# A change to a kernel

A Trainium2 kernel in raw Bass. Each change is traced through the code before it is run; then its result is given, and at the end why.

## The inputs

From the reference program:

~~~python
D_MODEL = 1024
BATCH = 1
SEQ = 1024
DEPTH = 1
CHUNK = 64
EPS = 1e-6
ATTN_HEADS = 16
ATTN_KV_HEADS = 4
Q_PER_KV = ATTN_HEADS // ATTN_KV_HEADS
HEAD_DIM = 64
ATTN_WIDTH = ATTN_HEADS * HEAD_DIM
KV_WIDTH = ATTN_KV_HEADS * HEAD_DIM
WINDOW = 128
WINDOW_CHUNKS = (WINDOW + CHUNK - 1) // CHUNK
BAND = WINDOW_CHUNKS * CHUNK
ROPE_THETA = 10000.0
SSD_EXPAND = 2
SSD_WIDTH = SSD_EXPAND * D_MODEL
SSD_HEAD_DIM = 64
SSD_HEADS = SSD_WIDTH // SSD_HEAD_DIM
SSD_GROUPS = 4
HEADS_PER_GROUP = SSD_HEADS // SSD_GROUPS
SSD_STATE = 128
CONV_WIDTH = 4
CONV_CHANNELS = SSD_WIDTH + 2 * SSD_GROUPS * SSD_STATE
IN_SIZES = (ATTN_WIDTH, KV_WIDTH, KV_WIDTH, ATTN_WIDTH, SSD_WIDTH, CONV_CHANNELS, SSD_HEADS, 2 * D_MODEL)
IN_WIDTH = 2 * ATTN_WIDTH + 2 * KV_WIDTH + SSD_WIDTH + CONV_CHANNELS + SSD_HEADS + 2 * D_MODEL
kernel_name = "hybrid_swa_sink_ssd_gated_merge"
_drawn_inputs = setup_inputs
def setup_inputs(seed: int = 0) -> dict:
    key = jax.random.key(seed)
    ks = jax.random.split(key, 20)
    f32 = jnp.float32
    x = jax.random.normal(ks[0], (BATCH, SEQ, D_MODEL), f32)
    norm_gain = 1.0 + 0.02 * jax.random.normal(ks[1], (DEPTH, D_MODEL), f32)
    w_in = jax.random.normal(ks[2], (DEPTH, D_MODEL, IN_WIDTH), f32) * D_MODEL ** -0.5
    b_gate = 0.02 * jax.random.normal(ks[3], (DEPTH, 2 * D_MODEL), f32)
    q_norm_gain = 1.0 + 0.02 * jax.random.normal(ks[4], (DEPTH, HEAD_DIM), f32)
    k_norm_gain = 1.0 + 0.02 * jax.random.normal(ks[5], (DEPTH, HEAD_DIM), f32)
    attn_sinks = 0.5 * jax.random.normal(ks[6], (DEPTH, ATTN_HEADS), f32)
    w_attn_proj = jax.random.normal(ks[7], (DEPTH, ATTN_WIDTH, D_MODEL), f32) * ATTN_WIDTH ** -0.5
    conv_w = jax.random.normal(ks[8], (DEPTH, CONV_WIDTH, CONV_CHANNELS), f32) * CONV_WIDTH ** -0.5
    conv_b = 0.02 * jax.random.normal(ks[9], (DEPTH, CONV_CHANNELS), f32)
    dt0 = jnp.exp(jax.random.uniform(ks[10], (DEPTH, SSD_HEADS), f32, np.log(1e-3), np.log(1e-1)))
    dt_bias = dt0 + jnp.log(-jnp.expm1(-dt0))
    a_log = jnp.log(jax.random.uniform(ks[11], (DEPTH, SSD_HEADS), f32, 1.0, 16.0))
    d_skip = 1.0 + 0.1 * jax.random.normal(ks[12], (DEPTH, SSD_HEADS), f32)
    ssd_norm_gain = 1.0 + 0.02 * jax.random.normal(ks[13], (DEPTH, SSD_WIDTH), f32)
    w_ssd_proj = jax.random.normal(ks[14], (DEPTH, SSD_WIDTH, D_MODEL), f32) * SSD_WIDTH ** -0.5
    w_out = jax.random.normal(ks[15], (DEPTH, D_MODEL, D_MODEL), f32) * D_MODEL ** -0.5
    return {"x": x, "norm_gain": norm_gain, "w_in": w_in, "b_gate": b_gate,
            "q_norm_gain": q_norm_gain, "k_norm_gain": k_norm_gain, "attn_sinks": attn_sinks,
            "w_attn_proj": w_attn_proj, "conv_w": conv_w, "conv_b": conv_b, "dt_bias": dt_bias,
            "a_log": a_log, "d_skip": d_skip, "ssd_norm_gain": ssd_norm_gain,
            "w_ssd_proj": w_ssd_proj, "w_out": w_out}
def setup_inputs(seed=0):
    import zlib
    import numpy as np
    out = dict(_drawn_inputs(seed))
    spreads = {}
    factors = {'norm_gain': 3.531,
     'b_gate': 8.0,
     'q_norm_gain': 8.0,
     'k_norm_gain': 8.0,
     'attn_sinks': 8.0,
     'conv_b': 14.408,
     'ssd_norm_gain': 29.4,
     'd_skip': 8.0}
    for name, (base, spread) in spreads.items():
        noise = np.random.default_rng([zlib.crc32(name.encode()), seed]).standard_normal(out[name].shape)
        drawn = base * np.exp(spread * noise) if base else spread * noise
        out[name] = __import__('jax').numpy.asarray(drawn.astype(out[name].dtype))
    for name, factor in factors.items():
        out[name] = (out[name] * factor).astype(out[name].dtype)
    return out
~~~

## The kernel

This version passes the check below. Parts that the changes do not touch are left out, as marked.

~~~python
import concourse.bass as bass
from concourse import mybir
from contextlib import ExitStack
import numpy as np
P = 128
T = 1024
DM = 1024
NT = T // P
NK = DM // P
HALF = T // 2
CH = 64
HD = 64
NH = 16
NKV = 4
GROUPS = 4
HG = 8
NHS = GROUPS * HG
V0, K0, Q0, X0U, Z0 = 1, 3, 5, 13, 37
PLAIN, UNITS = 45, 109
B2, B3 = 0, 32
# ... lines 21 to 37 left out
class Chain:
    def __init__(self, eng, sem):
        self.eng, self.sem, self.n = eng, sem, 0
    def link(self, ins):
        ins.then_inc(self.sem, 1)
        self.n = self.n + 1
        self.eng.wait_ge(self.sem, self.n)
    def loop(self, eng_loop, count, steps):
        base = self.n
        with eng_loop(0, count) as i:
            self.n = i * steps + base
# ... lines 49 to 54 stand in the diff
    ALU, ACT, AX = mybir.AluOpType, mybir.ActivationFunctionType, mybir.AxisListType
    ds = bass.ds
# ... lines 57 to 71 left out
    with root:
        def sbuf(name, shape, dt=f32):
            return root.enter_context(nc.sbuf_tensor("sb_" + name, shape, dt))
        def sems(*names):
            return [root.enter_context(nc.semaphore(n)) for n in names]
        cst = sbuf("cst", [P, BLOCK1_CONSTS])
        const_tiles = [(0, cst)]
        def C(name, lo=0, hi=None):
            b, e = CONST_AT[name]
            first, tile = const_tiles[b >= BLOCK1_CONSTS]
# ... lines 82 to 96 left out
        X0 = sbuf("X0", [P, 2, NK, T], f32r)
# ... lines 98 to 101 left out
        X1 = sbuf("X1", [P, 2, NK, T], f32r)
# ... lines 103 to 109 left out
        acc_all = acc[:, :, :].rearrange("p k t -> p (k t)")
        part_all = part[:, :, :].rearrange("p s t -> p (s t)")
        res_all = res[:, :, :].rearrange("p s t -> p (s t)")
        def carve(region, at, *shape):
            end = at + int(np.prod(shape))
            view = region[:, at:end]
            if len(shape) == 2:
                view = view.rearrange("p (a b) -> p a b", b=shape[1])
            elif len(shape) == 3:
                view = view.rearrange("p (a b c) -> p a b c", b=shape[1], c=shape[2])
            return view, end
        def flat(ap):
            return ap.rearrange("p a b -> p (a b)")
# ... lines 123 to 143 left out
        w_in = sems("w_in0", "w_in1")
        w_hi, w_lo, unit_done = sems("w_hi", "w_lo", "unit_done")
        p_hi, p_lo, prod = sems("p_hi", "p_lo", "prod")
        def load_w(sp, u, c, at):
            if u >= 2:
                sp.wait_ge(w_hi, at * c + (u - 1))
                sp.wait_ge(w_lo, at * c + (u - 1))
            src = a["w_units"][ds(at * c + (PLAIN + u), 1)] if c else a["w_units"][PLAIN + u:PLAIN + u + 1]
            sp.dma_start(raw_unit(u % 2), src.rearrange("a p c -> (a p) c")).then_inc(w_in[u % 2], 16)
# ... lines 153 to 189 left out
        (consts_in, block1_in, gain_in, rope_in, v_in1, v_hi, v_lo, dt_lo, x_sq, x_rt, xn_ready, xt_done, x_hi, x_lo,
         t_done, t_hi, t_lo, t_lo2, b12_copied, p1_copied, vd_done, v_copied, z_taken, dve_step) = sems(
            "consts_in", "block1_in", "gain_in", "rope_in", "v_in1", "v_hi", "v_lo", "dt_lo", "x_sq", "x_rt", "xn_ready", "xt_done", "x_hi", "x_lo",
            "t_done", "t_hi", "t_lo", "t_lo2", "b12_copied", "p1_copied", "vd_done", "v_copied", "z_taken", "dve_step")
        dt_dve, dt_act, dt_pe, csT_ready, cs_stored, pads_set, pads_in, sel_ready = sems(
# ... lines 195 to 198 left out
        (sum_done, u2_done, u3_done, c22_done, c21_done, c12_done, c11_taken) = sems(
            "sum_done", "u2_done", "u3_done", "c22_done", "c21_done", "c12_done", "c11_taken")
        (squared, act_a, act_b, swap_a, swap_b, dve_a, dve_b, k_rt, k_norm, ssq_done, ssq_copied,
         qst_rt, silu_done, b12_moved) = sems(
            "squared", "act_a", "act_b", "swap_a", "swap_b", "dve_a", "dve_b", "k_rt", "k_norm", "ssq_done", "ssq_copied",
            "qst_rt", "silu_done", "b12_moved")
        z_stored = sems("z_stored0", "z_stored1")
        v_stored = sems("v_stored0", "v_stored1")
        raw_in = sems("raw_in0", "raw_in1")
        x_in = sems("x_in0", "x_in1", "x_in23", "x_in45", "x_in67")
        stored = sems("stored0", "stored1")
# ... lines 210 to 245 left out
        def _(sp):
# ... lines 247 to 255 left out
            sp.dma_start(dtraw[:], a["w_units"][0].rearrange("p (k c) -> p k c", k=NK)[:, :, 0:NHS]).then_inc(v_in1, 16)
# ... lines 257 to 299 left out
        def _(pool):
# ... lines 301 to 306 left out
            def v_low(n, hi, lo, src):
                pool.wait_ge(v_hi, n + 1)
                nc.gpsimd.tensor_tensor(lo, src, hi.bitcast(f32), ALU.subtract).then_inc(v_lo, 1)
# ... lines 310 to 320 left out
            def product_low(n, idx):
                pool.wait_ge(p_hi, 7 * n + idx + 1)
                nc.gpsimd.tensor_tensor(ring(idx, 1), operand(n, order(n)[idx]), ring(idx, 0).bitcast(f32), ALU.subtract).then_inc(p_lo, 1)
            for q in range(4):
# ... lines 325 to 328 left out
                nc.gpsimd.tensor_tensor(t_block(1, q, 0, n), ttmp[q % 2][:, 0:n], t_block(0, q, 0, n).bitcast(f32), ALU.subtract).then_inc(t_lo, 1)
# ... lines 330 to 335 left out
        def _(act):
# ... lines 337 to 341 left out
            def x_high(n):
                act.wait_ge(xt_done, n + 1)
                nc.scalar.activation(x_block(0, n), x_banks(n).rearrange("p b (k t) -> p b k t", t=P), ACT.Copy).then_inc(x_hi, 1)
            def b12_copy(q):
# ... lines 346 to 349 left out
                nc.scalar.activation(ttmp[q % 2][:, 3].rearrange("p k t -> p (k t)"), x_banks(2 * q + 1)[:, 0, :], ACT.Copy).then_inc(b12_copied, 1)
            def t_high(q):
                act.wait_ge(t_done, q + 1)
                nc.scalar.activation(t_block(0, q), ttmp[q % 2][:], ACT.Copy).then_inc(t_hi, 1)
            def v_copy(n):
# ... lines 355 to 358 left out
                nc.scalar.activation(vst[:, n % 2, :], F[:, n % 2, 0:2 * P], ACT.Copy).then_inc(v_copied, 1)
                act.wait_ge(v_copied, n + 1)
                act.dma_start(v_d[CH + i * P:CH + (i + 1) * P, :], vst[:, n % 2, :]).then_inc(v_stored[n % 2], 16)
            def split(n, idx):
# ... lines 363 to 371 left out
                nc.scalar.activation(ring(idx, 0), operand(n, order(n)[idx]), ACT.Copy).then_inc(p_hi, 1)
# ... lines 373 to 381 left out
            def v_high(u):
                act.wait_ge(v_in1, 32)
                nc.scalar.activation(vw[:, 0, :, u * P:(u + 1) * P], raw_unit(u).rearrange("p (k c) -> p k c", k=NK),
                                     ACT.Copy).then_inc(v_hi, 1)
            for n in range(NT):
# ... lines 387 to 389 left out
                if n == 1:
                    v_high(1)
                    nc.scalar.activation(vw[:, 0, :, 2 * P:VD], dtraw[:], ACT.Copy).then_inc(v_hi, 1)
# ... lines 393 to 410 left out
            def free_raw_a(n):
# ... lines 412 to 416 left out
                else:
                    act.wait_ge(z_stored[0], 16 * (m + 1))
            def p1_copy(n):
# ... lines 420 to 425 left out
                nc.scalar.activation(u2[:], F[:, 0, :], ACT.Copy).then_inc(p1_copied, 1)
            def c11(n):
# ... lines 428 to 440 left out
                elif kind == "x":
                    nc.scalar.activation(raw[:, 0, 0:HALF], F[:, 0, :], ACT.Copy).then_inc(c11_taken, 1)
# ... lines 443 to 465 left out
            def post_a(n):
                kind, m = kinds[n], before_pair(kinds[n], n)
                act.wait_ge(c12_done, n + 1)
                if kind in ("k", "q"):
                    count = (m if kind == "k" else m + 1) * 2 + 2
# ... lines 471 to 496 left out
            for n in range(NPAIR):
# ... lines 498 to 523 left out
                if n == 2:
                    act.wait_ge(dt_pe, KSS_DONE)
                    act.wait_ge(dve_a, 1)
                    for u in range(2):
                        nc.scalar.activation(krms[:, u, :], flat(M[:, 2 * u:2 * u + 2, :]), ACT.Sqrt, bias=eps[:], scale=1.0 / HD).then_inc(k_rt, 1)
# ... lines 529 to 531 left out
                if n == 1:
                    act.wait_ge(dt_pe, CST_DONE)
                    nc.scalar.activation(csT[:, :], M[0:NHS, 2:4, :].rearrange("p b c -> p (b c)"), ACT.Copy).then_inc(csT_ready, 1)
                    act.wait_ge(csT_ready, 1)
                    act.dma_start(cs_d[:, :], csT[:, :]).then_inc(cs_stored, 16)
                if n == 7:
                    act.wait_ge(ssq_done, 8)
                    nc.scalar.activation(ssq_sb[:], M[:, 0, :], ACT.Copy).then_inc(ssq_copied, 1)
# ... lines 540 to 555 left out
        def _(dve):
            ch = Chain(dve, dve_step)
            ch.link(nc.vector.memset(eps[:], EPS))
            def x_low(n):
# ... lines 560 to 562 left out
                nc.vector.tensor_tensor(x_block(1, n), x_banks(n).rearrange("p b (k t) -> p b k t", t=P),
                                        x_block(0, n).bitcast(f32), ALU.subtract).then_inc(x_lo, 1)
            def combine_x(q):
# ... lines 566 to 572 left out
                nc.vector.tensor_tensor(tmp(1), A[:, 1, :], tmp(2), ALU.subtract).then_inc(t_done, 1)
# ... lines 574 to 576 left out
            def sums123(n):
# ... lines 578 to 583 left out
                nc.vector.tensor_tensor(sums[:, 1, :], sums[:, 0, :], raw_w(n, 0, 0), ALU.subtract).then_inc(sum_done, 1)
            def sum4(n):
                dve.wait_ge(p_lo, 7 * n + 2)
                dve.wait_ge(sum_done, 3 * n + 2)
                nc.vector.tensor_tensor(sums[:, 1, :], raw_w(n, 0, 1), sums[:, 1, :], ALU.subtract).then_inc(sum_done, 1)
            dve.wait_ge(gain_in, 16)
            for n in range(NT):
# ... lines 591 to 594 left out
                if n == 2:
                    dve.wait_ge(v_hi, 3)
                    nc.vector.tensor_tensor(vw[:, 1, :, 2 * P:VD], dtraw[:], vw[:, 0, :, 2 * P:VD].bitcast(f32),
                                            ALU.subtract).then_inc(dt_lo, 1)
# ... lines 599 to 612 left out
            nc.vector.tensor_tensor(t_block(1, 3, 2, 4), ttmp[1][:, 2:4], t_block(0, 3, 2, 4).bitcast(f32), ALU.subtract).then_inc(t_lo2, 1)
# ... lines 614 to 619 left out
            def free_raw_b(n):
                if n and kinds[n - 1] == "z":
                    dve.wait_ge(z_stored[1], 16 * (before_pair("z", n - 1) + 1))
# ... lines 623 to 634 left out
            def take_c12(n):
                dve.wait_ge(prod, 7 * n + 7)
                if n and kinds[n - 1] == "z":
                    dve.wait_ge(z_stored[0], 16 * (before_pair("z", n - 1) + 1))
                nc.vector.tensor_tensor(raw[:, 0, HALF:T], u2[:], F[:, 3, :], ALU.add).then_inc(c12_done, 1)
            def rope_first(u, count, k, n):
# ... lines 641 to 647 left out
                else:
                    dve.wait_ge(stored[u], 16 * (count - 1))
                nc.vector.tensor_tensor(res[:, u, :], raw[:, u, :], cos[:], ALU.mult)
            def rope_rest(u, count, k):
                dve.wait_ge((swap_a, swap_b)[u], 64 * count)
                if not k:
                    dve.wait_ge((dve_b, dve_a)[u], count - u)
                to = gqs[:, u, :] if k else conv_acc(1)
                ch.link(nc.vector.tensor_tensor(to, gqs[:, u, :], sin[:], ALU.mult))
                nc.vector.tensor_tensor(res[:, u, :], res[:, u, :], to, ALU.subtract).then_inc((dve_a, dve_b)[u], 1)
            def tap(unit, k):
                return C("conv_w")[:, 4 * unit + k:4 * unit + k + 1]
            def conv(m, u, back, n):
# ... lines 661 to 663 left out
                ins = nc.vector.scalar_tensor_tensor(to[:, back:], raw[:, u, 0:T - back], tap(2 * m + u, 3 - back), to[:, back:], ALU.mult, ALU.add)
# ... lines 665 to 678 left out
            dve.sem_inc(dt_dve, 1)
# ... lines 680 to 695 left out
            nc.vector.tensor_tensor(d0, dt_sb, neg_a[:].unsqueeze(1).to_broadcast([P, NT, NHS]), ALU.mult).then_inc(dt_dve, 1)
            for n in range(1, NPAIR):
# ... lines 698 to 711 left out
                elif kind in ("k", "q"):
                    k = kind == "k"
                    count = 1 if k else m + 2
                    take_c12(n - 1)
                    if k:
# ... lines 717 to 720 left out
                        nc.vector.tensor_tensor(t5, d0, cs_sb, ALU.subtract).then_inc(dt_dve, 1)
# ... lines 722 to 756 left out
        def _(pe):
# ... lines 758 to 810 left out
            def square_sums(i):
                pe.wait_ge(squared, 2 * (i + 2))
                pe.wait_ge(c11_taken, i + 4)
                for s in range(2):
                    n = 2 * i + s
                    first = 28 - (8 * (n // 4) + n % 4)
# ... lines 817 to 821 left out
            for n in range(8):
# ... lines 823 to 836 left out
                if n == 0:
# ... lines 838 to 840 left out
                    nc.tensor.matmul(M[:, 1, 0:NT * NHS], C("ones"), dA, start=True, stop=True).then_inc(dt_pe, 1)
# ... lines 842 to 870 left out
        assert w <= (NK - 1) * T
        pT, w = carve(X1_low, (NK - 1) * T, 2, 4, P)
        pT_heads = pT.rearrange("p n (a u) m -> p n u a m", u=2)
        ytmp, _ = carve(X1_low, (NK - 1) * T, 2, 512)
        dec, w = carve(X1_high, 0, 2, HG, P)
        xdt, w = carve(X1_high, w, GROUPS, 512)
        xdd, w = carve(X1_high, w, GROUPS, 512)
# ... lines 878 to 886 stand in the diff
        y_off = (O[:, 1, :], Tb[:, 1, :])
        (sc_done, xr_done, pt_done, pv_done, brt_done, cb_done, yd_done, yg_done, st_done) = sems(
            "sc_done", "xr_done", "pt_done", "pv_done", "brt_done", "cb_done", "yd_done", "yg_done", "st_done")
        (step2, negm_ready, sinkm_ready, norm_ready, xdt_ready, cbm_ready, wT_ready, y_taken,
         state_ready, yout_ready, ncs_ready, seg_ready) = sems(
            "step2", "negm_ready", "sinkm_ready", "norm_ready", "xdt_ready", "cbm_ready", "wT_ready",
            "y_taken", "state_ready", "yout_ready", "ncs_ready", "seg_ready")
        (probs_ready, sinke_ready, pT_ready, brow_ready, oT_ready, dec_ready, half_taken) = sems(
            "probs_ready", "sinke_ready", "pT_ready", "brow_ready", "oT_ready", "dec_ready", "half_taken")
# ... lines 896 to 901 stand in the diff
                                (y_taken, 1), (yout_ready, 1), (oT_ready, 2), (o_stored, 16), (y_stored, 16)):
                sp.sem_inc(sem, credit)
# ... lines 904 to 910 left out
            def load_bc(j, at_j):
                sp.wait_ge(yg_done, j * 4 + 1)
                sp.dma_start(bc[:], x_d[16:24, :, ds(at_j, P)].rearrange("n p t -> p n t")).then_inc(bc_in, 16)
            def tile_loads(j, at_j, first):
# ... lines 915 to 923 left out
                if first:
                    sp.wait_ge(prod, 7 * (NPAIR - 1) + 5)
# ... lines 926 to 938 stand in the diff
                    sp.dma_start(ecsb[HD * h:HD * h + HD],
                                 ecs_d.rearrange("(n u) t -> u n t", u=2)[h, :, ds(at_j, P)].partition_broadcast(HD)).then_inc(ecs_in, 16)
                for n in range(3, 6):
                    load_w(sp, B2 + n, 4, j)
            tile_loads(0, 0, True)
            with nc.sync.Fori(1, NT) as j:
                tile_loads(j, sp.snap(j * P), False)
        @block.tensor
        def _(pe):
            pe.wait_ge(c11_taken, NPAIR)
# ... lines 949 to 955 stand in the diff
                    to = (S, O)[r0 // 2]
# ... lines 957 to 963 left out
                def transpose4(bank, src, done):
                    for c in range(4):
                        last = nc.tensor.transpose(bank[:, c * P:(c + 1) * P], src(c), C("ident"))
                    last.then_inc(done, 1)
# ... lines 968 to 979 left out
                        last.then_inc(pv_done, 1)
# ... lines 981 to 987 stand in the diff
                def diag(g):
# ... lines 989 to 994 left out
                def off(g):
# ... lines 996 to 998 left out
                    last.then_inc(yg_done, 1)
                def new_state(g):
                    pe.wait_ge(xdd_ready, at(4, g + 1))
                    nc.tensor.matmul(S[:, g % 2, :], brow[:, g, :], xdd[:, g, :], start=True, stop=True).then_inc(st_done, 1)
# ... lines 1003 to 1011 left out
                pe.wait_ge(state_ready, at(4, 1))
# ... lines 1013 to 1042 left out
                diag(0)
                diag(1)
# ... lines 1045 to 1054 stand in the diff
                diag(2)
# ... lines 1056 to 1064 stand in the diff
            ch = Chain(dve, step2)
# ... lines 1066 to 1072 stand in the diff
                    return ap[:, ds(j, 1), lo:lo + n].rearrange("p a h -> p (a h)").unsqueeze(2).to_broadcast([P, n, width])
                def maxima(r):
                    bank = (S, O)[r // 2][:, r % 2, :].rearrange("p (c m) -> p c m", c=4)
                    ch.link(nc.vector.tensor_scalar(bank[0:CH, :, 0:CH], bank[0:CH, :, 0:CH],
                                                    C("pad_mask")[0:CH, ds(j, 1)], None, ALU.add))
                    h4 = slice(4 * r, 4 * r + 4)
                    ch.link(nc.vector.tensor_reduce(stat[:, 0, h4], bank, AX.X, ALU.max))
                    ch.link(nc.vector.scalar_tensor_tensor(stat[:, 1, h4], stat[:, 0, h4], -1.0,
# ... lines 1081 to 1110 left out
                def y_take(g):
                    to = flat(yo[:, 4 * g:4 * g + 4, :])
                    nc.vector.tensor_tensor(to, to, y_diag[g % 2], ALU.add)
                    nc.vector.tensor_tensor(ytmp[:, g % 2, :], y_off[g % 2], flat(ecsb[:, 4 * g:4 * g + 4, :]), ALU.mult).then_inc(y_taken, 1)
# ... lines 1115 to 1117 left out
                def add_state(g):
                    dve.wait_ge(st_done, at(4, g + 1))
                    dve.wait_ge(sdec_ready, at(4, g + 1))
                    nc.vector.tensor_tensor(state[:, g, :], state[:, g, :], S[:, g % 2, :], ALU.add).then_inc(state_ready, 1)
# ... lines 1122 to 1149 left out
                dve.wait_ge(xd_ready, at(4, 5))
                dve.wait_ge(ecs_in, at(32, 32))
# ... lines 1152 to 1159 stand in the diff
                y_out(1)
                y_out(0)
                dve.wait_ge(yg_done, at(4, 5))
# ... lines 1163 to 1170 stand in the diff
        @block.scalar
# ... lines 1172 to 1178 stand in the diff
                    act.wait_ge(negm_ready, at(4, r + 1))
                    for c in range(4):
                        h = 4 * r + c
                        last = nc.scalar.activation(probs[:, r, c, :], (S, O)[r // 2][:, r % 2, c * P:(c + 1) * P], ACT.Exp,
# ... lines 1183 to 1189 left out
                def probs_out(r):
                    act.wait_ge(pt_done, at(4, r + 1))
                    nc.scalar.activation(flat(pT[:, r % 2]), Tb[:, r % 2, :], ACT.Copy).then_inc(pT_ready, 1)
# ... lines 1193 to 1198 left out
                def take_half(h):
                    n, p = h // 2, (h // 2) % 2
                    act.wait_ge(unit_done, at(8, 2 * B2 + h + 1))
                    if h % 2 == 0:
                        act.wait_ge(stored[p], at(32, 16 * (n // 2) + BLOCK1_STORES))
                    nc.scalar.activation(res[:, p, (h % 2) * HALF:(h % 2 + 1) * HALF], F2[:, h % 2, :], ACT.Copy).then_inc(half_taken, 1)
                def unit_out(n):
                    p = n % 2
                    high(act, B2 + n + 2, 4, j)
                    act.wait_ge(half_taken, at(8, 2 * n + 4))
                    to = z_d[ds(j * 2 + (8 + n), 1)] if n < 2 else g_d[ds(j * 2 + (n - 2), 1)]
                    act.dma_start(to, res[:, p, :]).then_inc(stored[p], 16)
# ... lines 1211 to 1213 left out
                take_half(0)
# ... lines 1215 to 1217 left out
                take_half(1)
# ... lines 1219 to 1226 stand in the diff
                act.wait_ge(pv_done, at(2, 2))
# ... lines 1228 to 1230 left out
                take_half(3)
                unit_out(1)
                take_half(4)
# ... lines 1234 to 1236 left out
                take_half(5)
                unit_out(2)
# ... lines 1239 to 1254 stand in the diff
                    return ap[:, ds(j, 1), lo:lo + n].rearrange("p a h -> p (a h)").unsqueeze(2).to_broadcast([P, n, HD])
                def x_dd(g):
                    pool.wait_ge(xdt_ready, at(4, g + 1))
                    nc.gpsimd.tensor_tensor(xdd[:, g, :].rearrange("p (h d) -> p h d", d=HD),
                                            xdt[:, g, :].rearrange("p (h d) -> p h d", d=HD),
                                            per_head(de_sb, HG * g, HG), ALU.mult).then_inc(xdd_ready, 1)
                def decay_state(g):
# ... lines 1262 to 1281 stand in the diff
        (step3, silu3, gated, y_sq, sq_done, act_hi, act_lo, gateA_ready, gateB_ready, gr_ready, ms_done, ms_rt, rms_ready,
# ... lines 1283 to 1295 stand in the diff
            return M[:, t, :] if t < 4 else F[:, t - 4, :]
# ... lines 1297 to 1307 left out
        def _(sp):
# ... lines 1309 to 1316 left out
            for s in range(2):
                sp.sem_inc(a_stored[s], 16)
            sp.wait_ge(o_stored, 16 * (NT + 1))
            sp.wait_ge(xd_ready, 4 * NT + 1)
            for k in range(NK - 1):
                sp.dma_start(X1[:, 1, k, :].bitcast(f32), o_d[k]).then_inc(o_in[k], 16)
            sp.wait_ge(yout_ready, 4 * NT + 1)
            sp.dma_start(X1[:, 1, NK - 1, :].bitcast(f32), o_d[NK - 1]).then_inc(o_in[NK - 1], 16)
            for s in range(2):
                load_w(sp, B3 + 2 + s, 0, 0)
# ... lines 1327 to 1329 left out
            for s in range(2):
                load_gateA(0, s)
                load_y(X0, 0, 0, s)
            with nc.sync.Fori(0, 3) as i:
                for s in range(2):
                    sp.wait_ge(gateA_ready, i * 2 + (s + 1))
                    load_gateA(i + 1, s)
                    sp.wait_ge(act_lo, i * 2 + (NK + s + 1))
                    load_y(X0, 0, i + 1, s)
                    load_w(sp, B3 + 4 + s, 2, i)
            for s in range(2):
                sp.wait_ge(unit_done, 2 * (B3 + 8))
                sp.wait_ge(act_lo, NK + 7 + s)
                load_y(X1, 8, 0, s)
            def pass1_turn(i, s):
                load_w(sp, B3 + 10 + s, 2, i)
                sp.wait_ge(pair3_free[s], i * 2 + 2)
                sp.wait_ge(a_stored[s], i * 16 + 16)
                sp.dma_start(row(a_d[ds(i * 2 + s, 1)]), acc_tile(i, s)).then_inc(a_stored[s], 16)
            with nc.sync.Fori(0, 3) as i:
                for s in range(2):
                    pass1_turn(i, s)
                    sp.wait_ge(act_lo, i * 2 + (NK + 9 + s))
                    load_y(X1, 8, i + 1, s)
            for s in range(2):
                pass1_turn(3, s)
            sp.wait_ge(sq_done, 16)
            for s in range(2):
# ... lines 1358 to 1371 stand in the diff
            with nc.sync.Fori(0, 3) as i:
                for s in range(2):
                    load_w(sp, B3 + 26 + s, 2, i)
# ... lines 1375 to 1379 left out
            sp.wait_ge(out_stored, 16 * 2 * NT)
# ... lines 1381 to 1387 stand in the diff
                nc.gpsimd.tensor_tensor(part[:, s, :], tile(X, 1, i, s), tile(X, 1, i, s), ALU.mult).then_inc(y_sq, 1)
                pool.wait_ge(y_sq, i * 2 + (k0 + s + 2))
                ch.link(nc.gpsimd.tensor_tensor(ms, ms, part[:, s, :], ALU.add))
            for n0, X in ((0, X0), (8, X1)):
                for i in ch.loop(nc.gpsimd.Fori, 4, 2):
                    for s in range(2):
                        squares(X, n0, i, s)
                        low(pool, B3 + n0 + 2 + s, 2, i)
# ... lines 1396 to 1401 left out
            with nc.gpsimd.Fori(0, 3) as i:
                for s in range(2):
                    low(pool, B3 + 26 + s, 2, i)
        @block.scalar
        def _(act):
            def silu_and_high(X, q0, i, s):
                act.wait_ge(y_in[s], i * 32 + (16 * q0 + 32))
                nc.scalar.activation(tile(X, 0, i, s), tile(X, 0, i, s), ACT.Silu).then_inc(silu3, 1)
# ... lines 1410 to 1419 stand in the diff
                    nc.scalar.activation(acc_tile(i, s), acc_tile(i, s), ACT.Sigmoid,
                                         bias=C("b_gate", 0, 8)[:, ds(i * 2 + s, 1)]).then_inc(gateA_ready, 1)
                    silu_and_high(X0, 0, i, s)
                    high(act, B3 + 2 + s, 2, i)
            with nc.scalar.Fori(0, 4) as i:
                for s in range(2):
                    silu_and_high(X1, 8, i, s)
                    high(act, B3 + 10 + s, 2, i)
                    act.wait_ge(a_stored[s], i * 16 + 32)
                    nc.scalar.activation(acc_tile(i, s), pair3(s), ACT.Copy).then_inc(pair3_free[s], 2)
            act.wait_ge(ms_done, 1)
            nc.scalar.activation(ms, flat(M[:, 0:2, :]), ACT.Sqrt, bias=eps[:], scale=1.0 / (2 * DM)).then_inc(ms_rt, 1)
            def merged_high(i, s, h):
                act.wait_ge(acc_ready, i * 4 + (2 * s + h + 1))
                to = slice(h * HALF, (h + 1) * HALF)
                nc.scalar.activation(split_tile(X0, 0, i, s)[:, to], acc_tile(i, s)[:, to], ACT.Copy).then_inc(m_hi, 1)
# ... lines 1436 to 1443 left out
            with nc.scalar.Fori(0, 3) as i:
                for s in range(2):
                    high(act, B3 + 26 + s, 2, i)
        @block.vector
        def _(dve):
            ch = Chain(dve, step3)
            def gate_and_low(X, q0, i, s):
# ... lines 1451 to 1469 stand in the diff
                    dve.wait_ge(gateA_ready, i * 2 + (s + 1))
                    dve.wait_ge(unit_done, i * 4 + 2 * (B3 + s + 1))
                    nc.vector.tensor_tensor(acc_tile(i, s), acc_tile(i, s), pair3(s), ALU.mult).then_inc(pair3_free[s], 2)
            with nc.vector.Fori(0, 4) as i:
                for s in range(2):
                    gate_and_low(X1, 8, i, s)
            dve.wait_ge(ms_rt, 1)
            nc.vector.reciprocal(ms, ms).then_inc(rms_ready, 1)
            for i in ch.loop(nc.vector.Fori, 4, 8):
                for s in range(2):
                    for h in range(2):
                        to = slice(h * HALF, (h + 1) * HALF)
                        sum_b = acc_tile(i, s)[:, to]
                        dve.wait_ge(unit_done, i * 4 + (2 * (B3 + 16 + s) + h + 1))
                        ch.link(nc.vector.tensor_tensor(sum_b, sum_b, F[:, 2 * s + h, :], ALU.add))
                        dve.sem_inc(pair3_free[s], 1)
# ... lines 1486 to 1490 left out
                        nc.vector.tensor_tensor(split_tile(X0, 1, i, s)[:, to], sum_b, tile(X0, 0, i, s)[:, to],
                                                ALU.subtract).then_inc(m_lo, 1)
            dve.wait_ge(rows_in, 16 * NT)
            for c in range(2):
                for t in range(NT):
                    if t < NT - 1:
                        dve.wait_ge(row_done, (NT - 1) * c + t + 1)
                    else:
                        dve.wait_ge(unit_done, 2 * (B3 + 28 + 4 * c))
# ... lines 1500 to 1502 left out
        def _(pe):
            pe.sem_inc(out_ready, 8)
            def unit3(n, act, i, free=True, tiles=None):
                s = n % 2
                pe.wait_ge(w_hi, i * 2 + (B3 + n + 1))
                pe.wait_ge(w_lo, i * 2 + (B3 + n + 1))
                if free:
                    pe.wait_ge(pair3_free[s], i * 2 + 2 * (n // 2))
# ... lines 1511 to 1517 stand in the diff
                        last.then_inc(unit_done, 1)
                    else:
                        matmuls(F[:, 2 * s + h, :], s, row_act(act), h).then_inc(unit_done, 1)
            unit3(0, X1, 0, free=False, tiles=0)
            pe.wait_ge(half_taken, 8 * NT + 2)
            unit3(1, X1, 0, free=False)
            with nc.tensor.Fori(0, 3) as i:
                for s in range(2):
                    unit3(2 + s, X1, i)
            unit3(8, X0, 0, tiles=8)
            unit3(9, X0, 0)
            with nc.tensor.Fori(0, 3) as i:
                for s in range(2):
                    unit3(10 + s, X0, i)
            pe.wait_ge(act_lo, 24)
            pe.wait_ge(sq_done, 16)
            for h in range(2):
                last = nc.tensor.matmul(M[:, h, :], C("ones"), ms[:, h * HALF:(h + 1) * HALF], start=True, stop=True)
            last.then_inc(ms_done, 1)
            for n in (16, 17):
                unit3(n, X1, 0)
            with nc.tensor.Fori(0, 3) as i:
                for s in range(2):
                    unit3(18 + s, X1, i)
            with nc.tensor.Fori(0, 2) as c:
                for kp in range(4):
                    n = 24 + kp
                    slot = n % 2
                    pe.wait_ge(w_hi, c * 4 + (B3 + n + 1))
                    pe.wait_ge(w_lo, c * 4 + (B3 + n + 1))
# ... lines 1548 to 1609 left out
~~~

## The check

Each version is built for the chip and then run in the instruction-level simulator with its race detector on. The run must end, and the outputs must be finite and agree with the reference within bounds. A version can fail by a data race, a semaphore race, a deadlock, NaN or inf, wrong values, a read of memory that it has not written, or a refusal by the build. The simulator fills memory that was never written with NaN and refuses most reads of bytes that still belong to an earlier tile.

## Change 1, to the kernel above

~~~diff
--- before.py
+++ after.py
@@ -49,6 +49,10 @@
             self.k = 0
             yield i
         self.n = base + count * steps
+    def loop_and_last(self, eng_loop, count, steps):
+        for i in self.loop(eng_loop, count - 1, steps):
+            yield i, False
+        yield count - 1, True
 SCRATCH = "Internal"
 def build(nc, a, out):
     f32, f32r = mybir.dt.float32, mybir.dt.float32r
@@ -878,9 +882,9 @@
         brow, w = carve(X1_high, w, GROUPS, P)
         cbm, w = carve(X1_high, w, GROUPS, P)
         bc, w = carve(X1_high, w, 8, P)
-        csb, w = carve(acc_all, 0, NHS, P)
-        ecsb, w = carve(acc_all, w, 16, P)
+        ecsb, w = carve(acc_all, 0, 16, P)
         yo, w = carve(acc_all, w, 16, P)
+        csb, w = carve(acc_all, w, NHS, P)
         state, _ = carve(part[:, :, :].rearrange("p s t -> p (s t)"), 0, GROUPS, 512)
         F2, O, S, Tb = F[:, 2:4], F[:, 0:2], M[:, 0:2], M[:, 2:4]
         y_diag = (O[:, 0, :], Tb[:, 0, :])
@@ -896,6 +900,13 @@
         (xd_ready, xdd_ready, sdec_ready, state_zero) = sems("xd_ready", "xdd_ready", "sdec_ready", "state_zero")
         (q_in, k_in, x2_in, v_in, bc_in, cs_in, ecs_in, z_in, o_stored, y_stored) = sems(
             "q_in", "k_in", "x2_in", "v_in", "bc_in", "cs_in", "ecs_in", "z_in", "o_stored", "y_stored")
+        def tiles(loop):
+            with loop(0, NT - 1) as j:
+                yield j, False
+            yield NT - 1, True
+        o_in = sems(*[f"o_in{k}" for k in range(NK)])
+        o_hi, o_lo = sems("o_hi", "o_lo")
+        O_POOL = (3, 5)
         @block.sync
         def _(sp):
             for sem, credit in ((sc_done, 1), (xr_done, 1), (pv_done, 1), (yg_done, 1), (xd_ready, 1), (dec_ready, 1),
@@ -926,13 +937,13 @@
                     load_bc(j, at_j)
                 load_w(sp, B2 + 2, 4, j)
                 sp.wait_ge(dec_ready, j * 4 + 1)
-                if first:
-                    for p in range(2):
-                        sp.wait_ge(z_stored[p], 16 * 4)
                 sp.dma_start(csb[:], cs_d[:, ds(at_j, P)].partition_broadcast(P)).then_inc(cs_in, 16)
                 if not first:
                     load_bc(j, at_j)
                 sp.wait_ge(o_stored, j * 16 + 16)
+                if first:
+                    for p in range(2):
+                        sp.wait_ge(z_stored[p], 16 * 4)
                 sp.dma_start(zo[:], z_d[0:8, :, ds(at_j, P)].rearrange("n p t -> p n t")).then_inc(z_in, 16)
                 sp.wait_ge(y_taken, j * 4 + 1)
                 for h in range(2):
@@ -949,7 +960,7 @@
             pe.wait_ge(u2_done, NPAIR)
             pe.wait_ge(silu_done, NX)
             pe.wait_ge(b12_moved, 32)
-            with nc.tensor.Fori(0, NT) as j:
+            for j, last_tile in tiles(nc.tensor.Fori):
                 def at(n, k):
                     return j * n + k
                 def scores(r0):
@@ -981,7 +992,8 @@
                 def b_rows_and_cb():
                     pe.wait_ge(bc_in, at(16, 16))
                     pe.wait_ge(probs_ready, at(4, 4))
-                    transpose4(S[:, 0, :], lambda c: bc[:, c, :], brt_done)
+                    if not last_tile:
+                        transpose4(S[:, 0, :], lambda c: bc[:, c, :], brt_done)
                     for g in range(GROUPS):
                         last = nc.tensor.matmul(S[:, 1, g * P:(g + 1) * P], bc[:, g, :], bc[:, 4 + g, :], start=True, stop=True)
                     last.then_inc(cb_done, 1)
@@ -1045,10 +1057,11 @@
                 pe.wait_ge(state_zero, 1)
                 off(0)
                 off(1)
-                pe.wait_ge(brow_ready, at(1, 1))
                 pe.wait_ge(cbm_ready, at(1, 1))
-                new_state(0)
-                new_state(1)
+                if not last_tile:
+                    pe.wait_ge(brow_ready, at(1, 1))
+                    new_state(0)
+                    new_state(1)
                 half_unit(5)
                 half_unit(6)
                 pe.wait_ge(y_taken, at(4, 3))
@@ -1056,9 +1069,10 @@
                 diag(3)
                 off(2)
                 off(3)
-                pe.wait_ge(state_ready, at(4, 3))
-                new_state(2)
-                new_state(3)
+                if not last_tile:
+                    pe.wait_ge(state_ready, at(4, 3))
+                    new_state(2)
+                    new_state(3)
                 half_unit(7)
         @block.vector
         def _(dve):
@@ -1066,7 +1080,7 @@
             dve.sem_inc(state_ready, 1)
             nc.vector.tensor_scalar(ncs_sb[:], cs_sb, -1.0, None, ALU.mult).then_inc(ncs_ready, 1)
             ch.link(nc.vector.tensor_scalar(stat[:, 5, :], C("sinks"), -1.0, None, ALU.mult))
-            for j in ch.loop(nc.vector.Fori, NT, 4 * 3 + 2 * 2):
+            for j, last_tile in ch.loop_and_last(nc.vector.Fori, NT, 4 * 3 + 2 * 2):
                 def at(n, k):
                     return j * n + k
                 def per_head(ap, lo, n, width=HD):
@@ -1152,8 +1166,9 @@
                 dve.wait_ge(yg_done, at(4, 3))
                 y_take(1)
                 y_take(0)
-                add_state(0)
-                add_state(1)
+                if not last_tile:
+                    add_state(0)
+                    add_state(1)
                 weights_T(2)
                 weights_T(3)
                 dve.wait_ge(y_taken, at(4, 3))
@@ -1163,8 +1178,9 @@
                 dve.wait_ge(yout_ready, at(4, 3))
                 y_take(3)
                 y_take(2)
-                add_state(2)
-                add_state(3)
+                if not last_tile:
+                    add_state(2)
+                    add_state(3)
                 dve.wait_ge(y_taken, at(4, 5))
                 y_out(3)
                 y_out(2)
@@ -1172,7 +1188,7 @@
         def _(act):
             act.sem_inc(half_taken, 2)
             act.wait_ge(ncs_ready, 1)
-            with nc.scalar.Fori(0, NT) as j:
+            for j, last_tile in tiles(nc.scalar.Fori):
                 def at(n, k):
                     return j * n + k
                 def exps(r):
@@ -1219,8 +1235,9 @@
                 act.wait_ge(yout_ready, at(4, 1))
                 probs_out(0)
                 probs_out(1)
-                act.wait_ge(brt_done, at(1, 1))
-                nc.scalar.activation(flat(brow[:]), S[:, 0, :], ACT.Copy).then_inc(brow_ready, 1)
+                if not last_tile:
+                    act.wait_ge(brt_done, at(1, 1))
+                    nc.scalar.activation(flat(brow[:]), S[:, 0, :], ACT.Copy).then_inc(brow_ready, 1)
                 unit_out(0)
                 decay(0)
                 take_half(2)
@@ -1239,16 +1256,27 @@
                 act.wait_ge(oT_ready, at(2, 4))
                 act.dma_start(o_d[:, :, ds(j * P, P)].rearrange("n p t -> p n t"), zo[:]).then_inc(o_stored, 16)
                 take_half(6)
-                take_half(7)
-                unit_out(3)
+                if last_tile:
+                    act.wait_ge(yg_done, 4 * NT + 1)
+                    for k in range(NK):
+                        act.wait_ge(o_in[k], 16)
+                        nc.scalar.activation(X1[:, 0, k, :], X1[:, 1, k, :].bitcast(f32), ACT.Copy).then_inc(o_hi, 1)
+                else:
+                    take_half(7)
+                    unit_out(3)
                 act.wait_ge(yout_ready, at(4, 5))
                 act.dma_start(y_d[:, :, ds(j * P, P)].rearrange("n p t -> p n t"), yo[:]).then_inc(y_stored, 16)
+                if last_tile:
+                    take_half(7)
+                    unit_out(3)
         @block.gpsimd
         def _(pool):
             pool.wait_ge(c12_done, NPAIR)
             nc.gpsimd.memset(state[:], 0.0).then_inc(state_zero, 1)
             pool.wait_ge(state_zero, 1)
-            with nc.gpsimd.Fori(0, NT) as j:
+            for p in range(2):
+                pool.wait_ge(z_stored[p], 16 * 4)
+            for j, last_tile in tiles(nc.gpsimd.Fori):
                 def at(n, k):
                     return j * n + k
                 def per_head(ap, lo, n):
@@ -1262,20 +1290,28 @@
                     pool.wait_ge(yg_done, at(4, g + 2))
                     to = state[:, g, :].rearrange("p (h d) -> p h d", d=HD)
                     nc.gpsimd.tensor_tensor(to, to, per_head(cd_sb, HG * g, HG), ALU.mult).then_inc(sdec_ready, 1)
-                x_dd(0)
-                x_dd(1)
+                if not last_tile:
+                    x_dd(0)
+                    x_dd(1)
                 low(pool, B2 + 0 + 2, 4, j)
                 pool.wait_ge(x2_in, at(16, 16))
                 pool.wait_ge(y_stored, at(16, 16))
                 nc.gpsimd.tensor_tensor(yo[:], xb[:], C("d_skip").unsqueeze(2).to_broadcast([P, 16, P]), ALU.mult).then_inc(xd_ready, 4)
                 low(pool, B2 + 1 + 2, 4, j)
-                x_dd(2)
-                x_dd(3)
-                decay_state(0)
-                decay_state(1)
+                if not last_tile:
+                    x_dd(2)
+                    x_dd(3)
+                    decay_state(0)
+                    decay_state(1)
                 low(pool, B2 + 2 + 2, 4, j)
-                decay_state(2)
-                decay_state(3)
+                if last_tile:
+                    for k in O_POOL:
+                        pool.wait_ge(o_hi, k + 1)
+                        nc.gpsimd.tensor_tensor(X1[:, 1, k, :], X1[:, 1, k, :].bitcast(f32), X1[:, 0, k, :].bitcast(f32),
+                                                ALU.subtract).then_inc(o_lo, 1)
+                else:
+                    decay_state(2)
+                    decay_state(3)
                 low(pool, B2 + 3 + 2, 4, j)
         gate = res
         ms = ssd_sb[:, :].rearrange("p n t h -> p (n t h)")
@@ -1283,13 +1319,11 @@
          acc_ready, m_hi, m_lo, rows_in, row_done, out_ready, out_stored) = sems(
             "step3", "silu3", "gated", "y_sq", "sq_done", "act_hi", "act_lo", "gateA_ready", "gateB_ready", "gr_ready",
             "ms_done", "ms_rt", "rms_ready", "acc_ready", "m_hi", "m_lo", "rows_in", "row_done", "out_ready", "out_stored")
-        o_in = sems(*[f"o_in{k}" for k in range(NK)])
         gateA_in = sems("gateA_in0", "gateA_in1")
         y_in = sems("y_in0", "y_in1")
         merge_in = sems("merge_in0", "merge_in1")
         a_stored = sems("a_stored0", "a_stored1")
         pair3_free = sems("pair3_free0", "pair3_free1")
-        DVE_TILES = 2
         def pair3(p):
             return F[:, 2 * p:2 * p + 2, :].rearrange("p b c -> p (b c)")
         def row_bank(t):
@@ -1358,14 +1392,14 @@
                 load_merge(0, s)
             def load_rows(i, s):
                 sp.dma_start(acc_tile(i, s), a["x"][ds(i * (2 * P) + s * P, P), :]).then_inc(rows_in, 16)
+            load_w(sp, B3 + 18, 0, 0)
+            load_w(sp, B3 + 19, 0, 0)
             with nc.sync.Fori(0, 3) as i:
                 for s in range(2):
-                    load_w(sp, B3 + 18 + s, 2, i)
                     sp.wait_ge(m_lo, i * 4 + (2 * s + 2))
                     load_merge(i + 1, s)
+                    load_w(sp, B3 + 20 + s, 2, i)
                     load_rows(i, s)
-            for s in range(2):
-                load_w(sp, B3 + 24 + s, 0, 0)
             for s in range(2):
                 sp.wait_ge(m_lo, 14 + 2 * s)
                 load_rows(3, s)
@@ -1381,7 +1415,7 @@
         @block.gpsimd
         def _(pool):
             ch = Chain(pool, sq_done)
-            pool.wait_ge(sdec_ready, 4 * NT)
+            pool.wait_ge(sdec_ready, 4 * (NT - 1))
             nc.gpsimd.memset(ms, 0.0).then_inc(y_sq, 1)
             def squares(X, k0, i, s):
                 pool.wait_ge(gated, i * 2 + (k0 + s + 1))
@@ -1410,10 +1444,6 @@
                 act.wait_ge(gated, i * 2 + (q0 + s + 1))
                 nc.scalar.activation(split_tile(X, 0, i, s), tile(X, 1, i, s), ACT.Identity,
                                      scale=C("ssd_gain", q0, q0 + 8)[:, ds(i * 2 + s, 1)]).then_inc(act_hi, 1)
-            act.wait_ge(st_done, 4 * NT)
-            for k in range(DVE_TILES, NK):
-                act.wait_ge(o_in[k], 16)
-                nc.scalar.activation(X1[:, 0, k, :], X1[:, 1, k, :].bitcast(f32), ACT.Copy).then_inc(act_hi, 1)
             with nc.scalar.Fori(0, 4) as i:
                 for s in range(2):
                     act.wait_ge(gateA_in[s], i * 16 + 16)
@@ -1451,19 +1481,17 @@
                 y, n = tile(X, 1, i, s), q0 + s + 1
                 dve.wait_ge(silu3, i * 2 + n)
                 nc.vector.tensor_tensor(y, y, tile(X, 0, i, s), ALU.mult).then_inc(gated, 1)
-                dve.wait_ge(act_hi, i * 2 + (NK - DVE_TILES + n))
+                dve.wait_ge(act_hi, i * 2 + n)
                 dve.wait_ge(y_sq, i * 2 + (n + 1))
                 nc.vector.scalar_tensor_tensor(split_tile(X, 1, i, s), y, C("ssd_gain", q0, q0 + 8)[:, ds(i * 2 + s, 1)],
                                                tile(X, 0, i, s), ALU.mult, ALU.subtract).then_inc(act_lo, 1)
-            dve.wait_ge(st_done, 4 * NT)
             for k in range(NK):
-                if k < DVE_TILES:
-                    dve.wait_ge(o_in[k], 16)
-                    ch.link(nc.vector.tensor_copy(X1[:, 0, k, :], X1[:, 1, k, :].bitcast(f32)))
-                else:
-                    dve.wait_ge(act_hi, k - DVE_TILES + 1)
-                nc.vector.tensor_tensor(X1[:, 1, k, :], X1[:, 1, k, :].bitcast(f32), X1[:, 0, k, :].bitcast(f32),
-                                        ALU.subtract).then_inc(act_lo, 1)
+                if k not in O_POOL:
+                    dve.wait_ge(o_hi, k + 1)
+                    nc.vector.tensor_tensor(X1[:, 1, k, :], X1[:, 1, k, :].bitcast(f32), X1[:, 0, k, :].bitcast(f32),
+                                            ALU.subtract).then_inc(act_lo, 1)
+            dve.wait_ge(o_lo, len(O_POOL))
+            dve.sem_inc(act_lo, len(O_POOL))
             with nc.vector.Fori(0, 4) as i:
                 for s in range(2):
                     gate_and_low(X0, 0, i, s)
@@ -1511,7 +1539,10 @@
                 for h in range(2):
                     if tiles is not None and h == 0:
                         for k in range(NK):
-                            pe.wait_ge(act_lo, tiles + k + 1)
+                            if tiles == 0 and k in O_POOL:
+                                pe.wait_ge(o_lo, O_POOL.index(k) + 1)
+                            else:
+                                pe.wait_ge(act_lo, tiles + k + 1 - (0 if tiles else sum(q < k for q in O_POOL)))
                             for wp, ap in ((0, 0), (0, 1), (1, 0)):
                                 last = nc.tensor.matmul(F[:, 2 * s, :], weight(s, wp, k), act[:, ap, k, 0:HALF],
                                                         start=(k == 0 and wp == 0 and ap == 0), stop=(k == NK - 1 and wp == 1))
~~~

### Trace

1. Inventory.
- `loop_and_last` and `tiles` peel tile 7 from the `Fori` loops of PE, DVE, ACT and Pool.
- `ecsb`, `yo` and `csb` change order in `acc_all`; the `z_stored` waits move.
- `o_in` is created earlier; `o_hi`, `o_lo` and `O_POOL = (3, 5)` are new.
- In tile 7, `x_dd`, `decay_state`, the B transpose, `brow`, `new_state` and `add_state` are skipped.
- ACT makes the eight high halves of o in `X1[:, 0, k]` inside tile 7, before `take_half(7)` and `unit_out(3)`. Pool makes low halves 3 and 5, DVE the other six.
- Block 3: the `sdec_ready` target becomes 28, `act_hi` loses its offset of six, loads of units 18 to 25 shift, and PE waits are renumbered.

2. Peeling. `loop(…, 7, 16)` gives `n = i*16 + base`, then `base + 112`; the last body starts there with a plain integer. The old eighth trip began at the same value. `add_state` has no link, so skipping it leaves the 16 steps intact. `at(n, k)` with j = 7 gives the former last-trip targets. `ds(7, 1)` has integer arguments, as `tile_loads(0, 0, True)` already does. The numbering holds.

3. Space in `acc_all`: ecsb is 0..2047, yo 2048..4095, csb 4096..8191, totalling 8192 as before. Which bytes do the z stores read? The old code guarded csb, at 0..4095, with `z_stored`. In the new order Pool waits `z_stored[p], 16 * 4` for both p before writing yo, and SP waits the same before the ecsb DMAs. What block 1 keeps in columns 4096 and up is in left-out lines, so the earlier csb load stays a small unresolved risk.

4. Skipped state work. PE's tile 7 starts with `state_ready >= 29`: one credit plus 28 from tiles 0 to 6. `off(2)` and `off(3)` therefore read complete state. The `state_ready, at(4, 3)` wait lies inside the guard, so nobody waits for 31. The `brow_ready` wait is guarded too. Pool's final target 4 * 7 = 28 equals what `decay_state` increments. Whether hidden DVE lines wait for an `xdd_ready` of the current tile cannot be seen.

5. Overwriting `X1[:, 0]`. X1_high holds dec, xdt, xdd, brow, cbm and bc; loading `X1[:, 1, 7]` only after `yout_ready` matches ytmp in X1_low's tile 7. ACT waits `yg_done, 4 * NT + 1` = 33: credit 1 plus 32 from `off`. `diag(3)` precedes `off(3)` on PE, and the Trainium skill's page "TensorE: Matmul & The Clock Gate" states that matmuls complete in program order. So reads of xdt and bc are over, DVE's weights having been consumed. The last users of xdd and brow were in tile 6. This overwrite is ordered. The memset of `ms` follows Pool's `o_hi >= 6`, itself after yg_done 33, so it keeps the old ordering.

6. Can tile 7 deadlock? ACT waits `o_in[7]`, issued by SP after `yout_ready >= 33`. DVE supplies it after `y_take(2)`, which needs PE's `off(3)`, not `half_unit(7)`. SP must first load units 31, 32 and 33. Unit 33 needs w_hi >= 32, from `unit_out(1)`, and w_lo >= 32, from Pool's second `low`. Both come before the o work. Pool's third `low` handles unit 32; then it waits `o_hi` 4 and 6. ACT then runs `take_half(7)` and `unit_out(3)`, whose unit 33 is already loaded. No cycle appears. `o_stored` is incremented by the DMA ACT issues before this point.

7. Weight loads in pass two. Units 18 and 19 come first. Trips i = 0, 1, 2 load 20/21, 22/23 and 24/25. Trip 0 waits m_lo 2 (unit 16), trip 1 waits 6 (unit 18), trip 2 waits 10 (unit 20), each loaded before its wait. After the loop, m_lo 14 needs unit 22, loaded in trip 1. Each unit is loaded once and slot parity holds. The matching `high` lines are left out.

8. `act_hi` starts at zero for the gate work; DVE's `i * 2 + n` has n = q0+s+1, so trip 0 asks for 1 and 2, and X1 starts at 9 after eight. That agrees. The removed copies also removed two `ch.link` calls, and the Python count follows.

9. `act_lo` for o. DVE increments once for k = 0, 1, 2, 4, 6, 7, giving 1, 2, 3, 4, 5, 6. PE's formula asks 1, 2, 3 for k = 0..2; 4 for k = 4; 7-2 = 5 for k = 6; 8-2 = 6 for k = 7. k = 3 and 5 use `o_lo` 1 and 2. By value, the map is right.

10. What else can satisfy those waits? DVE follows its loop with `dve.wait_ge(o_lo, len(O_POOL))` and `dve.sem_inc(act_lo, len(O_POOL))`. Is the bare increment held until the k = 7 subtract completes? No `ch.link` or wait on `act_lo` stands between them. Pool can reach `o_lo` 2 after only `o_hi` 6, so that wait can already be met when DVE dispatches k = 7. The skill's page "PSUM — Partial Sum Buffer" says a sequencer-only semaphore operation waits for earlier instructions to be dispatched, not completed.

11. Follow values: after k = 6 completes, act_lo = 5. The k = 7 subtract is in flight. The bare increment makes 7. PE's k = 7 wait, `act_lo >= 6`, can pass before `X1[:, 1, 7, :]` is fully written. On another schedule the subtract makes 6 first. Two different increments can meet one wait, and only one carries the data. By contrast, `dve.sem_inc(pair3_free[s], 1)` comes after a `ch.link`, which waits for its producer.

12. Later values are sound: all six subtracts plus two make 8, and a threshold of 9 also needs a gate subtract, which completes after the six on the FIFO engine. The exposure is limited to the last o tiles of `unit3(0, X1, …, tiles=0)`.

13. Weighing: the peel, the counts and the early conversion close. The open layout question for csb is weaker. The main fault forecast is the unlinked `sem_inc` on `act_lo`, most naturally met as a semaphore race on PE's wait for 6, with a data race on tile 7 as its companion. A pass would require the simulator to order that increment behind the DVE subtracts; the riskiest access is then PE's read of `X1[:, 1, 7, :]`, with `act_lo >= 6` the closing line.

Verdict before the run: it fails with a semaphore race (chance of passing: 47 in 100).

### Result

The version failed with a semaphore race.

~~~text
SemaphoreRace: DVE (I-6710) increments semaphore 232:act_lo from 6 to 8 and is not ordered after PE (I-7045)'s wait for it >= 1, which can be met by DVE (I-6698) (incremented it to 1) and also by this update: on hardware the wait may pass after either.
~~~

## Trying a fix

Steps 10 and 11 found it: DVE's bare `sem_inc` of 2 (I-6710) is ordered after neither PE's wait for 1 (I-7045) nor the subtract counted there (I-6698). It needs a DVE wait for all six `act_lo` increments; that covers PE's waits for 1 to 6.

~~~diff
--- before.py
+++ after.py
@@ -1491,4 +1491,5 @@
                     nc.vector.tensor_tensor(X1[:, 1, k, :], X1[:, 1, k, :].bitcast(f32), X1[:, 0, k, :].bitcast(f32),
                                             ALU.subtract).then_inc(act_lo, 1)
+            dve.wait_ge(act_lo, NK - len(O_POOL))
             dve.wait_ge(o_lo, len(O_POOL))
             dve.sem_inc(act_lo, len(O_POOL))
~~~

DVE now waits for 8 - 2 = 6 before it adds 2, so every increment that PE's six waits count precedes the bare one. The six subtracts need only `o_hi`, so no cycle arises, and later targets still start from 8. The remaining risk is a second fault that the first hid, in the reordered `acc_all` regions at the start of block 3 or in the shifted unit loads, whose guards partly lie in left-out lines. Chance of passing: 85 in 100.

The patched version passed the check.

The pass confirms that the added wait closes the race on `act_lo` and brings no deadlock. The patched version was not run on a chip. The patch cures the fault: the bare increment stays, now behind all six completions, and later targets keep their values. It also holds DVE's later instructions until the last of its o subtracts has completed. The printed code shows no other place to mend.

## Why change 1 failed

The rule that decides: an increment that a wait for at least a count did not count, but that could help meet it in place of one it counted, is safe only when it is ordered after that wait, or after the increments that the wait counted. The rule is a settled property of such waits, and the check's message applies it. Before the change all eight `act_lo` increments for o were attached to DVE's own subtracts, so no bare increment could stand in for one.

A chip could be harmed: PE could multiply a low tile in `X1[:, 1, k, :]` that is still being written. How often is not known.

The trace in hindsight. Steps 10 and 11 decided it. Step 12, "The exposure is limited to the last o tiles", is false: a bare 2 meets even the k = 0 wait for 1. Step 13's "semaphore race on PE's wait for 6" is too narrow for the same reason: the increment can help meet any of the waits 1 to 6.

The patched version keeps the new `csb` layout and the peeled tile 7, so step 3's open doubt closes for the simulator only. Steps 3, 4 and 7 leaned in part on left-out lines. The companion data race was not reported in any run.

To carry over. When a change adds a bare `sem_inc` to a counter that engine instructions also raise on completion, check, for each wait on that counter that does not count it, that it is ordered after that wait or after the completions that the wait counts. A wait for those completions before the `sem_inc` is one way. Test every threshold, the lowest too, not just the highest.
